# A change to a kernel

A Trainium2 kernel in Tile for eight cores. Each change is traced through the code before it is run; then its result is given, and at the end why.

## The inputs

From the reference program:

~~~python
D_MODEL = 2048
BATCH = 1
SEQ = 256
DEPTH = 1
GRID_W = 64
CTX_LEN = 256
EPS = 1e-6
POOL_GROUPS = 4
POOL_WINDOWS = (2, 4, 8, 16)
POOL_W = D_MODEL // 2
POOL_GC = POOL_W // POOL_GROUPS
POOL_OUT = D_MODEL // POOL_GROUPS
FOUR_GROUPS = 4
FOUR_W = D_MODEL // 2
FOUR_GC = FOUR_W // FOUR_GROUPS
D_SSD = D_MODEL
HEAD_DIM = 64
SSD_HEADS = D_SSD // HEAD_DIM
SSD_GROUPS = 4
HEADS_PER_GROUP = SSD_HEADS // SSD_GROUPS
D_STATE = 128
CONV_W = 5
CHUNK = 128
D_FF = ((8 * D_MODEL // 3 + 255) // 256) * 256
XBC = D_SSD + 2 * SSD_GROUPS * D_STATE
SSD_IN = XBC + 2 * SSD_HEADS
Z_OFF = SSD_IN
POOL_OFF = Z_OFF + D_SSD
FOUR_OFF = POOL_OFF + POOL_W
GATE_OFF = FOUR_OFF + FOUR_W
N_IN = GATE_OFF + 3 * D_MODEL
kernel_name = "hybrid_pool_fourier_ssd_prefix_dit"
_drawn_inputs = setup_float32
def setup_float32(seed: int = 0) -> dict:
    key = jax.random.key(0)
    ks = jax.random.split(key, 26)
    f32 = jnp.float32
    nrm = lambda k, shape, s: jax.random.normal(k, shape, f32) * s
    dt0 = jnp.exp(jax.random.uniform(ks[12], (DEPTH, 2, SSD_HEADS), f32, math.log(1e-3), math.log(1e-1)))
    return {
        "x": nrm(ks[0], (BATCH, SEQ, D_MODEL), 1.0),
        "c": nrm(ks[1], (BATCH, D_MODEL), 1.0),
        "ctx": nrm(ks[2], (BATCH, CTX_LEN, D_MODEL), 1.0),
        "c_ctx": nrm(ks[3], (D_MODEL,), 1.0),
        "w_ada": nrm(ks[4], (DEPTH, D_MODEL, 6 * D_MODEL), 0.5 * D_MODEL ** -0.5),
        "b_ada": nrm(ks[5], (DEPTH, 6 * D_MODEL), 0.01),
        "norm_mix_w": 1.0 + nrm(ks[6], (DEPTH, D_MODEL), 0.05),
        "norm_ffn_w": 1.0 + nrm(ks[7], (DEPTH, D_MODEL), 0.05),
        "w_in": nrm(ks[8], (DEPTH, D_MODEL, N_IN), D_MODEL ** -0.5),
        "conv_w": nrm(ks[9], (DEPTH, CONV_W, XBC), CONV_W ** -0.5),
        "conv_b": nrm(ks[10], (DEPTH, XBC), 0.01),
        "a_log": jnp.log(jax.random.uniform(ks[11], (DEPTH, 2, SSD_HEADS), f32, 1.0, 16.0)),
        "dt_bias": dt0 + jnp.log(-jnp.expm1(-dt0)),
        "d_skip": 1.0 + nrm(ks[13], (DEPTH, SSD_HEADS), 0.1),
        "ssd_norm_w": 1.0 + nrm(ks[14], (DEPTH, D_SSD), 0.05),
        "w_ssd_out": nrm(ks[15], (DEPTH, D_SSD, D_MODEL), D_SSD ** -0.5),
        "w_pool": nrm(ks[16], (DEPTH, POOL_GROUPS, POOL_GC, POOL_OUT), POOL_GC ** -0.5),
        "pool_scale": 1.0 + nrm(ks[17], (DEPTH, D_MODEL), 0.05),
        "w_fourier": nrm(ks[18], (DEPTH, FOUR_W, D_MODEL), FOUR_W ** -0.5),
        "w_out": nrm(ks[19], (DEPTH, D_MODEL, D_MODEL), D_MODEL ** -0.5),
        "w_ffn_gate": nrm(ks[20], (DEPTH, D_MODEL, D_FF), D_MODEL ** -0.5),
        "w_ffn_up": nrm(ks[21], (DEPTH, D_MODEL, D_FF), D_MODEL ** -0.5),
        "w_ffn_down": nrm(ks[22], (DEPTH, D_FF, D_MODEL), D_FF ** -0.5),
        "final_norm_w": 1.0 + nrm(ks[23], (D_MODEL,), 0.05),
    }
def setup_float32(seed=0):
    import zlib
    import numpy as np
    out = dict(_drawn_inputs(seed))
    spreads = {}
    factors = {'ctx': 5.477,
     'c_ctx': 5.234,
     'b_ada': 4.558,
     'norm_mix_w': 3.438,
     'norm_ffn_w': 3.723,
     'conv_b': 59.61,
     'd_skip': 200.0,
     'ssd_norm_w': 23.834,
     'pool_scale': 6.794}
    for name, (base, spread) in spreads.items():
        noise = np.random.default_rng([zlib.crc32(name.encode()), seed]).standard_normal(out[name].shape)
        drawn = base * np.exp(spread * noise) if base else spread * noise
        out[name] = __import__('jax').numpy.asarray(drawn.astype(out[name].dtype))
    for name, factor in factors.items():
        out[name] = (out[name] * factor).astype(out[name].dtype)
    return out
def setup_inputs():
    return {k: jnp.asarray(v).astype(jnp.bfloat16) for k, v in setup_float32(0).items()}
~~~

## The kernel

This version passes the check below. Parts that the changes do not touch are left out, as marked.

~~~python
import numpy as np
import ml_dtypes
from concourse import mybir
import concourse.bass as bass
BF = mybir.dt.bfloat16
F32 = mybir.dt.float32
ACT = mybir.ActivationFunctionType
ALU = mybir.AluOpType
ET = mybir.EngineType
RG = [list(range(8))]
EPS = 1e-6
CORE = ("core_a", "core_b", "hbm")
# ... lines 13 to 21 left out
def _box(n, w):
# ... lines 23 to 25 left out
    m = np.zeros((n, n))
    for r in range(n):
        m[r, lo[r]:hi[r]] = 1.0 / (hi[r] - lo[r])
    return m
def _constants():
    b16 = ml_dtypes.bfloat16
# ... lines 32 to 38 stand in the diff
    cc = np.zeros((8, 128, 2, 512), b16)
    for r in range(8):
        if r % 2 == 0:
            k1, k2, c1, c2 = C, S, C, -S
        else:
            w = (2, 4, 8, 16)[r // 2]
            k1 = (np.kron(_box(4, w), _box(64, w)) - np.eye(256)).T
            k2, c1, c2 = np.zeros((256, 256)), np.eye(256), np.zeros((256, 256))
        kc[r] = np.concatenate([k1, k2], axis=1).reshape(2, 128, 512).transpose(1, 0, 2)
        cc[r] = np.concatenate([c1, c2], axis=1).reshape(2, 128, 512).transpose(1, 0, 2)
    selc = np.zeros((128, 8), np.float32)
# ... lines 50 to 53 left out
def bc(ap, axis, shape):
    return ap.unsqueeze(axis).to_broadcast(shape)
def kernel(tc, ins, outs):
    nc = tc.nc
    PE, V, A, G = nc.tensor, nc.vector, nc.scalar, nc.gpsimd
    out = outs[0]
    tri_c, id_c, kc_c, cc_c, selc_c = [nc.inline_tensor(c, name=n) for c, n in zip(_constants(), ("k_tri", "k_id", "k_kc", "k_cc", "k_selc"))]
    pid = nc.sync.partition_id()
    pidA = nc.scalar.partition_id()
    grp = pid // 2
    grpP = nc.tensor.partition_id() // 2
    loads = []
    held = []
    def after(later, earlier, why):
        tc.add_manual_dep(later.ins, earlier.ins.name, mybir.DependencyInfo(mybir.DependencyClass.Sync, mybir.DependencyReason.DATA), reason=why)
# ... lines 69 to 76 left out
    with tc.tile_pool(name="big", bufs=1) as big, tc.tile_pool(name="sm", bufs=1) as sm, \
            tc.tile_pool(name="ps", bufs=8, space=bass.MemoryType.PSUM) as pp, \
            tc.manual_schedule(engines={ET.PE, ET.SP, ET.DVE, ET.Activation, ET.Pool}):
        def B(name, shape, off, dt=BF):
            return big.tile(shape, dt, name=name, offset=off)
        def T(name, shape, dt=BF, tag=None):
            return sm.tile(shape, dt, name=name, tag=tag or name)
        def PS(name, shape, dt=F32):
            return pp.tile(shape, dt, name=name, tag="bank")
        def mm(o, l, r, start=False, stop=False):
            return PE.matmul(o, l, r, start=start, stop=stop, skip_group_check=True)
        w1 = B("w1", [128, 16, 512], 0)
        wz = B("wz", [128, 16, 256], 16384)
# ... lines 90 to 95 left out
        xraw = B("xraw", [128, 2, 2048], 107520)
        craw = B("craw", [128, 2, 2048], 115712)
        xnT = B("xnT", [128, 16, 512], 123904)
        ada1 = B("ada1", [128, 16, 512], 140288)
        rows = T("rows", [48, 128])
        rowsA = T("rowsA", [16, 128])
        V.memset(rows[:], 0.0)
        cv = T("cv", [128, 2, 16])
        nc.scalar.dma_start(out=cv[:, 0, :], in_=ins["c"][0].rearrange("(p k) -> p k", p=128))
# ... lines 105 to 110 stand in the diff
        nc.scalar.dma_start(out=rowsA[12:14, :], in_=ins["norm_mix_w"][0][bass.ds(pidA * 256, 256)].rearrange("(j p) -> j p", p=128))
        nc.scalar.dma_start(out=rowsA[14:16, :], in_=ins["norm_ffn_w"][0][bass.ds(pidA * 256, 256)].rearrange("(j p) -> j p", p=128))
        small = []
        def ld(out, in_):
            small.append((out, in_))
        def rowld(r0, vec, off, n):
# ... lines 117 to 140 stand in the diff
            load(o, i)
            for _ in range(n):
                if small:
                    a, b = small.pop(0)
                    nc.sync.dma_start(out=a, in_=b)
        kp = lambda ap: ap.rearrange("(k p) n -> p k n", p=128)
        pk = lambda ap: ap.rearrange("(p k) n -> p k n", p=128)
        win = kp(ins["w_in"][0])
        wada = pk(ins["w_ada"][0])
        for tt in range(2):
# ... lines 151 to 160 stand in the diff
        V.memset(ones_m[:], 1.0)
        neghalf = T("neghalf", [128, 2], F32)
        G.memset(neghalf[:], -0.5)
        e8 = T("e8", [128, 8], F32)
        G.memset(e8[:], float(np.e))
        class Exchange:
# ... lines 167 to 171 left out
            def send(self, dst, src, pattern="R p f -> S p R f", how="repeat"):
                sem = self.cc.sems[self.n]
                self.n += 1
                self.open.append((sem, self.cc.remote_dma_broadcast_einops(dst, src, remote_sem=sem, **{how: pattern}), dst))
            def wait(self, n=1):
                for _ in range(n):
                    sem, inc, dst = self.open.pop(0)
                    self.cc.wait_inc(sem, inc, acquire=[dst])
            def close(self):
                self.cm.__exit__(None, None, None)
        def hilo(dst, src):
            V.tensor_copy(dst[:, 0:2], src)
            return V.tensor_tensor(dst[:, 2:4], src, dst[:, 0:2], ALU.subtract)
        adag = T("adag", [128, 8, 8], F32)
# ... lines 186 to 204 stand in the diff
                for kk in range(2):
                    for tt in range(2):
# ... lines 207 to 219 stand in the diff
        V.tensor_copy(colsA[:], colpA[:])
        bada_col = lambda ch: colsA[:, 0:12].rearrange("p (j c) -> p c j", c=6)[:, ch, :]
        rnorm(1, xraw, 1)
        adav = T("adav", [128, 2, 4], F32)
        sc_t = T("sc_t", [128, 2, 2], F32)
        for ch in (1, 0):
            ap1 = PS("ap1", [128, 2, 2])
            for j in range(2):
                for k in range(16):
                    mm(ap1[:, j, :], ada1[:, k, ch * 256 + j * 128:ch * 256 + (j + 1) * 128], cs[:, k, :], start=(j == 0 and k == 0), stop=(k == 15))
            for j in range(2):
                if ch == 1:
# ... lines 232 to 251 stand in the diff
        for h in range(2):
            load(wpf[:, 8 * h:8 * h + 8, :], win[:, 8 * h:8 * h + 8, bass.ds(grp * 256 - (pid % 2) * 1024 + 6208, 256)])
        hT = B("hT", [128, 16, 512], 140288)
        def modulate(c0, v, plan):
            for k in range(16):
                o, i, a, b = hT[:, k, c0:c0 + 256], xnT[:, k, c0:c0 + 256], adat(k, v), adat(k, v + 1)
# ... lines 258 to 261 left out
                    {"V": V, "G": G}[e].tensor_scalar(o, i, a, b, ALU.mult, ALU.add)
        modulate(0, 0, "VVG")
        uT = T("uT", [128, 4, 260])
        uTc = T("uTc", [128, 3, 260])
# ... lines 266 to 268 left out
        def proj(uo, c0, cts):
            n = len(cts)
            p_ = PS("pj", [128, 2, 256])
            for k in range(16):
                for i, ct in enumerate(cts):
                    mm(p_[:, i, :], w1[:, k, ct * 128:(ct + 1) * 128], hT[:, k, c0:c0 + 256], start=(i == 0 and k == 0), stop=(k == 15))
            A.copy(uo[:, cts[0]:cts[0] + n, 2:258], p_[:, 0:n, :])
        dtp = PS("dtp", [128, 4, 8])
        def dtproj(tts):
# ... lines 278 to 307 stand in the diff
        ada2 = []
        def load_wg(i):
            wgs.append(B("wg%d" % i, [128, 16, 256], 57344 + 8192 * i))
            for h in range(2):
                load(wgs[i][:, 8 * h:8 * h + 8, :], win[:, 8 * h:8 * h + 8, bass.ds(pid * 256 + 7232 + 2048 * i, 256)])
# ... lines 313 to 322 left out
        load(wpool[:], ins["w_pool"][0][bass.ds(grp, 1), :, bass.ds((pid % 2) * 256, 256)].rearrange("o (c p) e -> p (o c) e", p=128))
        load(wfour[:], kp(ins["w_fourier"][0]))
        for h in range(2):
            load(wssd[:, 8 * h:8 * h + 8, :], kp(ins["w_ssd_out"][0])[:, 8 * h:8 * h + 8, :])
        load_ada2(2)
        for h in range(2):
# ... lines 329 to 352 stand in the diff
        V.scalar_tensor_tensor(tmp8[:], dtv[:], -1.0, dtv[:], ALU.mult, ALU.min)
        A.activation(tmp8[:], tmp8[:], ACT.Exp)
        A.activation(tmp8[:], tmp8[:], ACT.Ln, bias=1.0)
        V.scalar_tensor_tensor(dtv[:], dtv[:], 0.0, tmp8[:], ALU.max, ALU.add)
        da2 = T("da2", [128, 2, 128], F32)
        G.memset(da2[:], 0.0)
        dac = T("dac", [128, 2, 8], F32)
        for tt in range(2):
# ... lines 361 to 368 left out
        for st in range(2):
            G.tensor_tensor(q4(xk, st), q4(xs, st), bc(brd[:, 16:20], 2, [128, 4, 64]), ALU.mult)
            for d in range(2):
# ... lines 372 to 377 stand in the diff
        mm(rp[64:128, :], da2[:, 1, 64:128], tri[:, 128:384], start=True)
        mm(rp[64:128, 0:128], da2[:, 0, 64:128], tri[:, 256:384], stop=True)
        R = T("R", [128, 256])
        V.tensor_copy(R[:], rp[:])
        V.tensor_tensor(R[32:64, :], rp[32:64, :], R[32:64, :], ALU.subtract)
        V.tensor_tensor(R[96:128, :], rp[96:128, :], R[96:128, :], ALU.subtract)
        cd = PS("cd", [128, 2, 8])
        onesf = tri[:, 128:256]
        mm(cd[:, 0, 0:4], tri[:, 256:384], dac[:, 0, 0:4], start=True)
        mm(cd[:, 0, 0:4], onesf, dac[:, 1, 0:4], stop=True)
        mm(cd[:, 1, 0:4], tri[:, 256:384], dac[:, 1, 0:4], stop=True)
        mm(cd[:, 0, 4:8], tri[:, 0:128], dac[:, 0, 4:8], stop=True)
        mm(cd[:, 1, 4:8], onesf, dac[:, 0, 4:8])
# ... lines 391 to 412 stand in the diff
        nA = T("nA", [128, 2, 8], F32)
        V.tensor_scalar(nA[:], asp[:], -1.0, None, ALU.mult)
        eA = B("eA", [128, 8, 256], 95232)
# ... lines 416 to 422 left out
        db1 = B("db1", [128, 4, 256], 115712, F32)
        CBf0 = T("CBf0", [128, 256])
        CBf1 = T("CBf1", [128, 128])
# ... lines 426 to 431 stand in the diff
                for i in range(2):
                    hd = 4 * d + 2 * hh + i
                    mm(bp[:, i, :], sel[:, hd, :], R[:], start=(i == 0), stop=True)
                for i in range(2):
# ... lines 436 to 440 left out
                    else:
                        V.tensor_scalar(db0[:, h, :], bp[:, i, 0:128], nA[:, 0, hd:hd + 1], 0.0, ALU.add, ALU.min)
                        V.tensor_scalar(db1[:, h, :], bp[:, i, :], nA[:, 1, hd:hd + 1], 0.0, ALU.add, ALU.min)
                A.activation(eA[:, 4 * d + 2 * hh:4 * d + 2 * hh + 2, :], bp[:], ACT.Exp)
                if d == 0 and hh == 0:
                    V.tensor_tensor(wdec[:], wdec[:], dtv[:, 2:4, :], ALU.mult)
                    for dd in range(2):
                        for st in range(2):
# ... lines 449 to 456 stand in the diff
        V.tensor_tensor(CBb1[:], cbp[:, 1, :], tri[:, 128:384], ALU.mult)
        for E_, CB, n in ((Ef0, CBf0, 256), (Ef1, CBf1, 128), (Eb0, CBb0, 128), (Eb1, CBb1, 256)):
            V.tensor_tensor(E_[:], E_[:], bc(CB[:], 1, [128, 4, n]), ALU.mult)
        V.tensor_tensor(eA[:], eA[:], bc(BC[:, 1, :], 1, [128, 8, 256]), ALU.mult)
        Y0 = B("Y0", [128, 8, 260], 107520)
        Y1 = B("Y1", [128, 8, 256], 107520 + 4160)
        Fg = B("Fg", [128, 8, 2, 256], 115840)
        Bg = T("Bg", [128, 8, 2])
# ... lines 465 to 474 stand in the diff
        uf = B("uf", [128, 2, 256], 129024)
        p_ = PS("pf", [128, 2, 256])
        for tt in range(2):
            for k in range(16):
                mm(p_[:, tt, :], hT[:, k, tt * 128:(tt + 1) * 128], wpf[:, k, :], start=(tt == 0 and k == 0), stop=(k == 15))
        A.copy(uf[:], p_[:])
# ... lines 481 to 487 left out
        def gates(i):
            p_ = PS("gt", [128, 2, 256])
# ... lines 490 to 495 left out
        first = True
        for pr in range(2):
            for st in range(2):
                mm(yp[:, pr, st * 128:(st + 1) * 128], xk[:, st, pr * 128:(pr + 1) * 128], ident[:], start=first)
                first = False
        for pr in range(2):
            for i in range(2):
# ... lines 503 to 505 left out
                mm(o, xd[0][:, 0, hc], Ef0[:, h, :])
                mm(o[:, 128:256], xd[0][:, 1, hc], Ef1[:, h, :])
                mm(o[:, 0:128], xd[1][:, 0, hc], Eb0[:, h, :])
# ... lines 509 to 528 stand in the diff
                mm(ssp[:, tt:tt + 1], sq[:, j, tt * 128:(tt + 1) * 128], ones_c[:], start=(tt == 0 and j == 0), stop=(j == 1))
        hilo(y0[:, 256:260], ssp[:])
        xb.send(Y0[:], y0[:])
        xb.send(Y1[:], y1[:])
        fp = PS("fp", [128, 2, 256])
        for o in range(2):
            for ct in range(2):
                for i in range(2):
                    mm(fp[:, o, :], cc_[:, ct, i * 256 + o * 128:i * 256 + (o + 1) * 128], gf[:, ct, i * 256:(i + 1) * 256], start=(o == 0 and ct == 0 and i == 0), stop=(ct == 1 and i == 1))
# ... lines 538 to 558 stand in the diff
        V.tensor_scalar(ssg[:], ssg[:], 0.25 / 512, EPS, ALU.mult, ALU.add)
        G.tensor_tensor(ssg[:].rearrange("p g t -> p (g t)"), ssg[:].rearrange("p g t -> p (g t)"), neghalf[:, 0:1].to_broadcast([128, 8]), ALU.pow)
        xb.wait(2)
        xb.close()
        dg8 = T("dg8", [128, 8, 128])
        V.tensor_tensor(dg8[:], bc(ident[:], 1, [128, 8, 128]), bc(ssg[:].rearrange("p g t -> p (g t)"), 2, [128, 8, 128]), ALU.mult)
        gates(2)
        rb = T("rb", [128, 4, 256], tag="cs4")
        for i in range(2):
            p_ = PS("rbp", [128, 2, 256])
            mm(p_[:].rearrange("p a b -> p (a b)"), ones_m[:], dg8[:, 4 * i:4 * i + 4, :].rearrange("p a b -> p (a b)"), start=True, stop=True)
            A.copy(rb[:, 2 * i:2 * i + 2, :], p_[:])
        ppl = PS("ypl", [128, 2, 256])
        for j in range(2):
            for ct in range(2):
                mm(ppl[:, j, :], wpool[:, ct, j * 128:(j + 1) * 128], Fg[:, bass.ds(grpP * 2 + 1, 1), ct, :].rearrange("p o t -> p (o t)"), start=(j == 0 and ct == 0), stop=(ct == 1))
        pfo = PS("yfo", [128, 2, 256])
        for j in range(2):
            for r in range(8):
# ... lines 578 to 584 stand in the diff
            V.tensor_tensor(yn[:, 2 * g:2 * g + 2, 1, :], Y1[:, 2 * g:2 * g + 2, :], bc(rb[:, g, :], 1, [128, 2, 256]), ALU.mult)
        V.scalar_tensor_tensor(ypl[:], th[:, 0], 1.0, ypl[:], ALU.add, ALU.mult)
        yfo = T("yfo_s", [128, 2, 256], F32)
        V.scalar_tensor_tensor(yfo[:], th[:, 1], 1.0, pfo[:], ALU.add, ALU.mult)
        V.tensor_tensor(ypl[:], ypl[:], yfo[:], ALU.add)
        gus = [B("gu%d" % q, [128, 4, 1408], 11264 * q) for q in range(4)]
# ... lines 591 to 601 left out
        D0 = B("D0", [128, 8, 256], 124032)
        D1 = B("D1", [128, 8, 260], 128128)
# ... lines 604 to 607 left out
        for j in range(2):
            for k in range(16):
                mm(ysp[j][:], wssd[:, k, j * 128:(j + 1) * 128], yn[:, k // 2, k % 2, :], start=(k == 0), stop=(k == 15))
            V.scalar_tensor_tensor(m32s[:, j, :], th[:, 2, j, :], 1.0, ysp[j][:], ALU.add, ALU.mult)
            held[:] = [V.tensor_tensor(mb[:, j, :], m32s[:, j, :], ypl[:, j, :], ALU.add)]
            xcd.send(C_[j][:], mb[:, j, :])
        xcd.wait(2)
        wdn = B("wdn", [128, 6, 2048], 45056)
# ... lines 616 to 621 stand in the diff
        for j in range(2):
            for tt in range(2):
                PE.transpose(xTp[:, j, tt * 128:(tt + 1) * 128], xown[:, tt, j * 128:(j + 1) * 128], ident[:])
        xT = T("xT", [128, 2, 256])
        A.copy(xT[:], xTp[:])
        bfp = PS("bfp", [128, 11])
        def bias_part(ms):
            for m in ms:
                for k in range(16):
                    mm(bfp[:, m:m + 1], gu(k, m), Bg[:, k // 2, k % 2:k % 2 + 1], start=(m == 0 and k == 0), stop=(k == 15))
# ... lines 632 to 636 left out
        xn32 = T("xn32", [128, 2, 256], F32, tag="dg")
        xhi = T("xhi", [128, 2, 256], tag="xc")
        xlo = T("xlo", [128, 2, 256], tag="xs")
        sq2 = T("sq2", [128, 2, 256], tag="sz")
        s0 = T("s0", [128, 256])
        s1 = T("s1", [128, 260])
        for j in range(2):
            V.scalar_tensor_tensor(xn32[:, j, :], olp[j][:], gm[:, j:j + 1], xT[:, j, :], ALU.mult, ALU.add)
            V.tensor_scalar((s0, s1)[j][:, 0:256], xn32[:, j, :], Af[:, j:j + 1], None, ALU.mult)
# ... lines 646 to 651 stand in the diff
                mm(ssp2[:, tt:tt + 1], sq2[:, j, tt * 128:(tt + 1) * 128], ones_c[:], start=(tt == 0 and j == 0), stop=(j == 1))
        held[:] = [hilo(s1[:, 256:260], ssp2[:])]
        xcd.send(D1[:], s1[:])
        xcd.wait(2)
        xcd.close()
        for q in range(3, 5):
# ... lines 658 to 680 stand in the diff
        G.tensor_tensor(sst[:], sst[:], neghalf[:], ALU.pow)
        dgr = T("dgr", [128, 2, 128])
        V.tensor_tensor(dgr[:], bc(ident[:], 1, [128, 2, 128]), bc(sst[:], 2, [128, 2, 128]), ALU.mult)
        rb2p = PS("rb2p", [128, 256])
# ... lines 685 to 692 stand in the diff
        for q in (5, 0, 1, 2, 3, 4):
            g_, u_, s_ = gsc[q % 2], usc[q % 2], sil[q % 2]
# ... lines 695 to 701 left out
            else:
                V.tensor_tensor(g_[:], acc[ga][:, gb, :], rb2[:], ALU.mult)
                A.activation(s_[0:64, :], g_[0:64, :], ACT.Silu, bias=bfs[0:64, 5:6])
                V.tensor_scalar(u_[64:128, :], g_[64:128, :], bfs[64:128, 5:6], None, ALU.add)
                V.tensor_copy(u_[0:64, :], u_[64:128, :])
                V.tensor_tensor(hid[0:64, 5, :], u_[0:64, :], s_[0:64, :], ALU.mult)
        def down(part, jj, s2, tt, qs, p_, first, nj):
            for i in range(2):
# ... lines 710 to 717 stand in the diff
        part1 = [B("part1%d" % j, [128, 8, 1, 128], 144576 + 2048 * j) for j in range(2)]
        E0 = B("E0", [128, 8, 2, 128], 132288)
        E1 = [B("E1%d" % j, [128, 8, 1, 128], 136384 + 2048 * j) for j in range(2)]
        pre = [PS("dn", [128, 2, 2, 128]) for _ in range(2)]
        for s2 in range(2):
            down(part0, 0, s2, 0, (5, 0, 1, 2, 3), pre[s2], True, 2)
        for s2 in range(4):
            if s2 < 2:
                p_ = pre[s2]
                down(part0, 0, s2, 0, (4,), p_, False, 2)
            else:
                p_ = PS("dn", [128, 2, 2, 128])
                down(part0, 0, s2, 0, (5, 0, 1, 2, 3, 4), p_, True, 2)
            evac(s2, part0, p_, s2)
# ... lines 732 to 764 stand in the diff
            rf = T("rf%d" % tt, [128, 1], F32)
            V.tensor_reduce(rf[:], F_[:, :, 256:258], axis=mybir.AxisListType.XY, op=ALU.add)
            V.tensor_scalar(rf[:], rf[:], 1.0 / 2048, EPS, ALU.mult, ALU.add)
            G.tensor_tensor(rf[:], rf[:], neghalf[:, 0:1], ALU.pow)
            o_ = B("o%d" % tt, [128, 8, 256], 115840 + 4096 * tt)
            for h in range(2):
                a = 4 * h
# ... lines 772 to 781 stand in the diff
~~~

## The check

Each version is built for the chip and then run in the instruction-level simulator with its race detector on. The run must end, and the outputs must be finite and agree with the reference within bounds. A version can fail by a data race, a semaphore race, a deadlock, NaN or inf, wrong values, a read of memory that it has not written, or a refusal by the build. The simulator fills memory that was never written with NaN and refuses most reads of bytes that still belong to an earlier tile. Tile gives a tile its slot at its first write; tiles of one tag take their slots in the order in which the code first writes them, while other ready work may be reordered; a deadlock over slots is found when the kernel is built.

## Change 1, to the kernel above

~~~diff
--- before.py
+++ after.py
@@ -32,7 +32,7 @@
     t = np.arange(128)
     U = (t[:, None] <= t[None, :]).astype(np.float32)
     L = (t[:, None] >= t[None, :]).astype(np.float32)
-    tri = np.concatenate([U, np.ones((128, 128), np.float32), L, np.eye(128, dtype=np.float32)], axis=1)
+    tri = np.concatenate([U, np.ones((128, 128), np.float32), L], axis=1).astype(b16)
     a = 2 * np.pi * np.outer(np.arange(256), np.arange(256)) / 256
     C, S = np.cos(a) / 16, np.sin(a) / 16
     kc = np.zeros((8, 128, 2, 512), b16)
@@ -105,6 +105,10 @@
         nc.scalar.dma_start(out=cv[:, 1, :], in_=ins["c_ctx"].rearrange("(p k) -> p k", p=128))
         ident = T("ident", [128, 128])
         nc.scalar.dma_start(out=ident[:], in_=id_c[:])
+        ones_c = T("ones_c", [128, 1])
+        V.memset(ones_c[:], 1.0)
+        warm = T("warm", [128, 1])
+        A.activation(warm[:], ones_c[:], ACT.Silu)
         bada = ins["b_ada"][0].rearrange("(c n) -> c n", c=6)
         for j in range(2):
             nc.scalar.dma_start(out=rowsA[6 * j:6 * j + 6, :], in_=bada[:, bass.ds(pidA * 256 + j * 128, 128)])
@@ -117,24 +121,26 @@
             ld(rows[r0:r0 + n, :], vec[bass.ds(off, n * 128)].rearrange("(j p) -> j p", p=128))
         brow = T("brow", [1, 288])
         V.memset(brow[0:1, 16:32], 0.0)
+        cbrow = T("cbrow", [1, 384])
         for ct in range(4):
             off = pid * 256 + ct * 128 if ct < 2 else 2048 + (ct - 2) * 512 + grp * 128
             ld(rows[16 + 5 * ct:21 + 5 * ct, :], ins["conv_w"][0][:, bass.ds(off, 128)])
             if ct >= 2:
                 rowld(36 + ct, ins["conv_b"][0], off, 1)
-        rowld(40, ins["ssd_norm_w"][0], pid * 256, 2)
-        rowld(42, ins["pool_scale"][0], pid * 256, 2)
+        ld(cbrow[0:1, 0:256], ins["conv_b"][0][bass.ds(pid * 256, 256)].unsqueeze(0))
+        ld(cbrow[0:1, 256:384], ins["conv_b"][0][bass.ds(2048 + grp * 128, 128)].unsqueeze(0))
         for i, n in enumerate(("dt_bias", "a_log")):
             ld(brow[0:1, 8 * i:8 * i + 8], ins[n][0][:, bass.ds(pid * 4, 4)].unsqueeze(0))
         ld(brow[0:1, 16:20], ins["d_skip"][0][bass.ds(pid * 4, 4)].unsqueeze(0))
         ld(brow[0:1, 32:288], ins["final_norm_w"][bass.ds(pid * 256, 256)].unsqueeze(0))
-        cbrow = T("cbrow", [1, 384])
-        ld(cbrow[0:1, 0:256], ins["conv_b"][0][bass.ds(pid * 256, 256)].unsqueeze(0))
-        ld(cbrow[0:1, 256:384], ins["conv_b"][0][bass.ds(2048 + grp * 128, 128)].unsqueeze(0))
+        rows2 = T("rows2", [4, 128])
+        ld(rows2[0:2, :], ins["ssd_norm_w"][0][bass.ds(pid * 256, 256)].rearrange("(j p) -> j p", p=128))
+        ld(rows2[2:4, :], ins["pool_scale"][0][bass.ds(pid * 256, 256)].rearrange("(j p) -> j p", p=128))
         selc = T("selc", [128, 8])
         ld(selc[:], selc_c[:])
-        tri = T("tri", [128, 512], F32)
-        ld(tri[:], tri_c[:])
+        trib = T("trib", [128, 384])
+        ld(trib[:], tri_c[:])
+        tri = T("tri", [128, 384], F32)
         kc = T("kc", [128, 2, 512], tag="cs4")
         cc_ = T("cc", [128, 2, 512], tag="cc")
         def load2(o, i, n=2):
@@ -151,10 +157,8 @@
             load(xraw[:, tt, :], ins["x"][0][tt * 128:(tt + 1) * 128, :])
         for ch in (1, 0):
             for h in range(2):
-                load2(ada1[:, 8 * h:8 * h + 8, ch * 256:(ch + 1) * 256], wada[:, 8 * h:8 * h + 8, bass.ds(ch * 2048 + pid * 256, 256)], 2 * (ch == 0))
+                load2(ada1[:, 8 * h:8 * h + 8, ch * 256:(ch + 1) * 256], wada[:, 8 * h:8 * h + 8, bass.ds(ch * 2048 + pid * 256, 256)], 2)
         load2(w1[:, 0:8, 0:256], win[:, 0:8, bass.ds(pid * 256, 256)])
-        ones_c = T("ones_c", [128, 1])
-        V.memset(ones_c[:], 1.0)
         ones_r = T("ones_r", [1, 128])
         V.memset(ones_r[:], 1.0)
         ones_m = T("ones_m", [128, 128])
@@ -186,19 +190,17 @@
         xa = Exchange(adag[:])
         cs = T("cs", [128, 16, 2])
         A.activation(cs[:].rearrange("p k v -> p v k"), cv[:], ACT.Silu)
-        ss = T("ss", [128, 4], F32)
+        ss = T("ss", [128, 4, 2], F32)
         junk = B("junk", [128, 2048], 57344)
         junk2 = B("junk2", [128, 2048], 61440)
         rst = T("rst", [128, 4], F32)
-        def sumsq(i, raw, tt, on_act):
-            if on_act:
-                A.activation(junk2[:], raw[:, tt, :], ACT.Square, accum_out=ss[:, i:i + 1])
-            else:
-                V.scalar_tensor_tensor(junk[:], raw[:, tt, :], 1.0, raw[:, tt, :], ALU.mult, ALU.mult, accum_out=ss[:, i:i + 1])
+        def sumsq(i, raw, tt):
+            V.scalar_tensor_tensor(junk[:, 0:960], raw[:, tt, 0:960], 1.0, raw[:, tt, 0:960], ALU.mult, ALU.mult, accum_out=ss[:, i, 0:1])
+            A.activation(junk2[:, 0:1088], raw[:, tt, 960:2048], ACT.Square, accum_out=ss[:, i, 1:2])
         def rnorm(i, raw, tt):
-            V.tensor_scalar(rst[:, i:i + 1], ss[:, i:i + 1], 1.0 / 2048, EPS, ALU.mult, ALU.add)
+            V.tensor_scalar(rst[:, i:i + 1], ss[:, i, 0:1], ss[:, i, 1:2], 2048 * EPS, ALU.add, ALU.add)
             G.tensor_tensor(rst[:, i:i + 1], rst[:, i:i + 1], neghalf[:, 0:1], ALU.pow)
-            V.tensor_scalar(raw[:, tt, :], raw[:, tt, :], rst[:, i:i + 1], None, ALU.mult)
+            V.tensor_scalar(raw[:, tt, :], raw[:, tt, :], rst[:, i:i + 1], float(np.sqrt(2048.0)), ALU.mult, ALU.mult)
         def xpose(raw, c0):
             for k2 in range(8):
                 tp = PS("tp", [128, 2, 256], BF)
@@ -207,13 +209,14 @@
                         k = 2 * k2 + kk
                         PE.transpose(tp[:, kk, tt * 128:(tt + 1) * 128], raw[:, tt, k * 128:(k + 1) * 128], ident[:])
                 dst = xnT[:, 2 * k2:2 * k2 + 2, c0:c0 + 256]
-                if k2 % 2 == 0:
-                    V.tensor_copy(dst, tp[:])
+                if k2 in (1, 4, 6):
+                    A.copy(dst, tp[:])
                 else:
-                    A.copy(dst, tp[:])
-        sumsq(0, xraw, 0, False)
-        sumsq(1, xraw, 1, True)
+                    last = V.tensor_copy(dst, tp[:])
+            return last
+        sumsq(0, xraw, 0)
         rnorm(0, xraw, 0)
+        sumsq(1, xraw, 1)
         colpA = PS("colpA", [128, 16], BF)
         PE.transpose(colpA[:], rowsA[:], ident[0:16, 0:16])
         colsA = T("colsA", [128, 16], F32)
@@ -232,20 +235,21 @@
                     V.tensor_scalar(sc_t[:, j, :], ap1[:, j, :], bada_col(1)[:, j:j + 1], 1.0, ALU.add, ALU.add)
                     V.tensor_scalar(adav[:, j, 0::2], sc_t[:, j, :], colsA[:, 12 + j:13 + j], None, ALU.mult)
                 else:
-                    held[:] = [V.tensor_scalar(adav[:, j, 1::2], ap1[:, j, :], bada_col(0)[:, j:j + 1], None, ALU.add)]
+                    V.tensor_scalar(adav[:, j, 1::2], ap1[:, j, :], bada_col(0)[:, j:j + 1], None, ALU.add)
             if ch == 1:
-                xpose(xraw, 0)
+                xdone = xpose(xraw, 0)
         xa.send(adag[:], adav[:].rearrange("p j v -> p (j v)"))
         xa.wait()
         xa.close()
         adat = lambda k, v: adag[:, k // 2, 4 * (k % 2) + v:4 * (k % 2) + v + 1]
         load2(w1[:, 8:16, 0:256], win[:, 8:16, bass.ds(pid * 256, 256)])
+        held[:] = [xdone]
         for tt in range(2):
             load2(craw[:, tt, :], ins["ctx"][0][tt * 128:(tt + 1) * 128, :])
+        load2(w1[:, :, 256:384], win[:, :, bass.ds(grp * 128 + 2048, 128)], 9)
         wdt = T("wdt", [128, 16, 8])
         for d in range(2):
             load2(wdt[:, :, 4 * d:4 * d + 4], win[:, :, bass.ds(pid * 4 + 3072 + 32 * d, 4)], 4)
-        load2(w1[:, :, 256:384], win[:, :, bass.ds(grp * 128 + 2048, 128)], 9)
         load2(w1[:, :, 384:512], win[:, :, bass.ds(grp * 128 + 2560, 128)])
         for h in range(2):
             load(wz[:, 8 * h:8 * h + 8, :], win[:, 8 * h:8 * h + 8, bass.ds(pid * 256 + 3136, 256)])
@@ -278,30 +282,35 @@
             for tt in tts:
                 for k in range(16):
                     mm(dtp[:, tt, :], hT[:, k, tt * 128:(tt + 1) * 128], wdt[:, k, :], start=(tt == 0 and k == 0), stop=(k == 15))
-        sumsq(2, craw, 0, True)
-        sumsq(3, craw, 1, True)
         proj(uT, 0, [0, 1])
-        dtproj((0, 1))
-        rnorm(2, craw, 0)
-        rnorm(3, craw, 1)
         colp = PS("colp", [128, 48], BF)
         PE.transpose(colp[:], rows[:], ident[0:48, 0:48])
         cols = T("cols", [128, 48], F32)
         V.tensor_copy(cols[:], colp[:])
-        bcp = PS("bcp", [128, 288])
-        mm(bcp[:], ones_r[:], brow[:], start=True, stop=True)
-        brd = T("brd", [128, 288], F32)
-        V.tensor_copy(brd[:, 0:20], bcp[:, 0:20])
-        A.copy(brd[:, 32:288], bcp[:, 32:288])
-        diag = T("diag", [128, 20, 128], tag="dg")
-        for i in range(10):
-            V.tensor_scalar(diag[:, i, :], ident[:], cols[:, 16 + i:17 + i], None, ALU.mult)
+        diag = T("diag", [128, 15, 128], tag="dg")
+        def mkdiag(a, b):
+            for i in range(a, b):
+                V.tensor_scalar(diag[:, i, :], ident[:], cols[:, 16 + i:17 + i], None, ALU.mult)
+        mkdiag(0, 10)
+        sumsq(2, craw, 0)
+        rnorm(2, craw, 0)
+        sumsq(3, craw, 1)
+        rnorm(3, craw, 1)
+        def conv_t(uo, dst):
+            p_ = PS("cvp", [128, 2, 256])
+            for tt in range(2):
+                mm(p_[:, tt, :], ones_r[:], cbrow[0:1, 0:256], start=(tt == 0))
+            for tt in range(2):
+                for ct in range(2):
+                    for tap in range(5):
+                        mm(p_[:, tt, ct * 128:(ct + 1) * 128], uo[:, ct, tap + tt * 128:tap + tt * 128 + 128], diag[:, 5 * ct + tap, :], stop=(ct == 1 and tap == 4))
+            A.activation(dst[:], p_[:], ACT.Silu)
+        xs = T("xs", [128, 2, 256], tag="xs")
+        xc = T("xc", [128, 2, 256], tag="xc")
+        conv_t(uT, xs)
+        proj(uT, 0, [2])
         xpose(craw, 256)
-        nega = T("nega", [128, 8], F32)
         modulate(256, 2, "VAVVG")
-        G.tensor_tensor(nega[:], e8[:], brd[:, 8:16], ALU.pow)
-        sel = B("sel", [128, 8, 128], 123904)
-        G.tensor_copy(sel[:], bc(selc[:], 2, [128, 8, 128]))
         load(kc[:], kc_c[bass.ds(pid, 1)].rearrange("o p a b -> p (o a) b"))
         load(cc_[:], cc_c[bass.ds(pid, 1)].rearrange("o p a b -> p (o a) b"))
         wgs = []
@@ -329,24 +338,33 @@
             load(wout[:, 8 * h:8 * h + 8, :], kp(ins["w_out"][0])[:, 8 * h:8 * h + 8, :])
         xown = T("xown", [128, 2, 256])
         load(xown[:], ins["x"][0].rearrange("(a p) d -> p a d", p=128)[:, :, bass.ds(pid * 256, 256)])
-        def conv_t(uo, dst):
-            p_ = PS("cvp", [128, 2, 256])
-            first = True
-            for tt in range(2):
-                mm(p_[:, tt, :], ones_r[:], cbrow[0:1, 0:256], start=first)
-                first = False
-                for ct in range(2):
-                    for tap in range(5):
-                        mm(p_[:, tt, ct * 128:(ct + 1) * 128], uo[:, ct, tap + tt * 128:tap + tt * 128 + 128], diag[:, 5 * ct + tap, :], stop=(ct == 1 and tap == 4))
-            A.activation(dst[:], p_[:], ACT.Silu)
-        xs = T("xs", [128, 2, 256], tag="xs")
-        xc = T("xc", [128, 2, 256], tag="xc")
-        conv_t(uT, xs)
-        proj(uT, 0, [2])
-        for i in range(10, 20):
-            V.tensor_scalar(diag[:, i, :], ident[:], cols[:, 16 + i:17 + i], None, ALU.mult)
+        bcp = PS("bcp", [128, 288])
+        mm(bcp[:], ones_r[:], brow[:], start=True, stop=True)
+        brd = T("brd", [128, 288], F32)
+        V.tensor_copy(brd[:, 0:20], bcp[:, 0:20])
+        A.copy(brd[:, 32:288], bcp[:, 32:288])
+        nega = T("nega", [128, 8], F32)
+        G.tensor_tensor(nega[:], e8[:], brd[:, 8:16], ALU.pow)
+        sel = B("sel", [128, 8, 128], 123904)
+        G.tensor_copy(sel[:], bc(selc[:], 2, [128, 8, 128]))
+        G.tensor_copy(tri[:], trib[:])
+        mkdiag(10, 15)
+        def conv_col(e, ct, acc):
+            w = lambda tap: cols[:, 16 + 5 * ct + tap:17 + 5 * ct + tap]
+            e.tensor_scalar(acc[:], uT[:, ct, 0:256], w(0), 0.0, ALU.mult, ALU.add)
+            for tap in range(1, 5):
+                src = uT[:, ct, tap:tap + 256]
+                if e is V:
+                    V.scalar_tensor_tensor(acc[:], src, w(tap), acc[:], ALU.mult, ALU.add)
+                else:
+                    G.tensor_scalar(gtmp[:], src, w(tap), 0.0, ALU.mult, ALU.add)
+                    G.tensor_tensor(acc[:], acc[:], gtmp[:], ALU.add)
+        gtmp = T("gtmp", [128, 256], F32)
+        accB = T("accB", [128, 256], F32)
+        accC = T("accC", [128, 256], F32)
+        conv_col(G, 2, accB)
         proj(uTc, 256, [0, 1])
-        dtproj((2, 3))
+        dtproj((0, 1, 2, 3))
         dtv = T("dtv", [128, 4, 8], F32)
         tmp8 = T("tmp8", [128, 4, 8], F32)
         V.tensor_tensor(dtv[:], dtp[:], bc(brd[:, 0:8], 1, [128, 4, 8]), ALU.add)
@@ -372,6 +390,19 @@
                 G.tensor_tensor(q4(xd[d], st), q4(xs, st), bc(dtv[:, st, 4 * d:4 * d + 4], 2, [128, 4, 64]), ALU.mult)
         proj(uTc, 256, [2])
         proj(uT, 0, [3])
+        conv_col(V, 3, accC)
+        conv_t(uTc, xc)
+        Bc = T("Bc", [128, 2, 128])
+        p_ = PS("bct", [128, 2, 128])
+        for tt in range(2):
+            mm(p_[:, tt, :], ones_r[:], cbrow[0:1, 256:384], start=(tt == 0))
+        for tt in range(2):
+            for tap in range(5):
+                mm(p_[:, tt, :], uTc[:, 2, tap + tt * 128:tap + tt * 128 + 128], diag[:, 10 + tap, :], stop=(tap == 4))
+        A.activation(Bc[:], p_[:], ACT.Silu)
+        BC = T("BC", [128, 2, 256])
+        for i, acc in enumerate((accB, accC)):
+            A.activation(BC[:, i, :], acc[:], ACT.Silu, bias=cols[:, 38 + i:39 + i])
         rp = PS("rp", [128, 256])
         mm(rp[0:64, :], da2[:, 0, 0:64], tri[:, 0:256], start=True)
         mm(rp[0:64, 128:256], da2[:, 1, 0:64], tri[:, 0:128], stop=True)
@@ -391,22 +422,12 @@
         mm(cd[:, 1, 4:8], tri[:, 0:128], dac[:, 1, 4:8], stop=True)
         wdec = T("wdec", [128, 2, 8], F32)
         V.tensor_tensor(wdec[:], cd[:], dac[:], ALU.subtract)
-        conv_t(uTc, xc)
-        BC = T("BC", [128, 2, 256])
-        p_ = PS("bcc", [128, 2, 256])
-        for i in range(2):
-            for tap in range(5):
-                mm(p_[:, i, :], diag[:, 10 + 5 * i + tap, :], uT[:, 2 + i, tap:tap + 256], start=(i == 0 and tap == 0), stop=(tap == 4))
-        for i in range(2):
-            A.activation(BC[:, i, :], p_[:, i, :], ACT.Silu, bias=cols[:, 38 + i:39 + i])
-        Bc = T("Bc", [128, 2, 128])
-        p_ = PS("bct", [128, 2, 128])
-        for tt in range(2):
-            mm(p_[:, tt, :], ones_r[:], cbrow[0:1, 256:384], start=(tt == 0))
-            for tap in range(5):
-                mm(p_[:, tt, :], uTc[:, 2, tap + tt * 128:tap + tt * 128 + 128], diag[:, 10 + tap, :], stop=(tap == 4))
-        A.activation(Bc[:], p_[:], ACT.Silu)
         A.activation(wdec[:], wdec[:], ACT.Exp)
+        zp = PS("zp", [128, 2, 256])
+        def zproj(j):
+            for k in range(16):
+                mm(zp[:, j, :], wz[:, k, j * 128:(j + 1) * 128], hT[:, k, 0:256], start=(j == 0 and k == 0), stop=(k == 15))
+        zproj(0)
         asp = PS("asp", [128, 2, 8])
         for st in range(2):
             mm(asp[:, st, :], R[:, st * 128:(st + 1) * 128], selc[:], start=(st == 0), stop=True)
@@ -426,6 +447,8 @@
         CBb0 = T("CBb0", [128, 128])
         CBb1 = T("CBb1", [128, 256])
         cbp = PS("cbp", [128, 2, 256])
+        for st in range(2):
+            mm(cbp[:, st, :], BC[:, 0, st * 128:(st + 1) * 128], BC[:, 1, :], start=(st == 0), stop=True)
         for d in range(2):
             for hh in range(2):
                 bp = PS("bp", [128, 2, 256])
@@ -449,8 +472,6 @@
                             G.tensor_tensor(q4(xw[dd], st), q4(xc, st), bc(wdec[:, st, 4 * dd:4 * dd + 4], 2, [128, 4, 64]), ALU.mult)
             for E_, D_ in (((Ef0, df0), (Ef1, df1)), ((Eb0, db0), (Eb1, db1)))[d]:
                 A.activation(E_[:], D_[:], ACT.Exp)
-        for st in range(2):
-            mm(cbp[:, st, :], BC[:, 0, st * 128:(st + 1) * 128], BC[:, 1, :], start=(st == 0), stop=True)
         V.tensor_tensor(CBf0[:], cbp[:, 0, :], tri[:, 0:256], ALU.mult)
         V.tensor_tensor(CBf1[:], cbp[:, 1, 128:256], tri[:, 0:128], ALU.mult)
         V.tensor_tensor(CBb0[:], cbp[:, 0, 0:128], tri[:, 256:384], ALU.mult)
@@ -465,10 +486,7 @@
         fl = lambda t_: t_[:].rearrange("p r c t -> p r (c t)")
         xb = Exchange(Y0[:], Y1[:], fl(Fg), Bg[:])
         tz = T("tz", [128, 2, 256])
-        zp = PS("zp", [128, 2, 256])
-        for j in range(2):
-            for k in range(16):
-                mm(zp[:, j, :], wz[:, k, j * 128:(j + 1) * 128], hT[:, k, 0:256], start=(j == 0 and k == 0), stop=(k == 15))
+        zproj(1)
         A.activation(tz[:], zp[:], ACT.Tanh, scale=0.5)
         sz = T("sz", [128, 2, 256], tag="sz")
         V.scalar_tensor_tensor(sz[:], tz[:], 1.0, zp[:], ALU.add, ALU.mult)
@@ -509,20 +527,37 @@
                 mm(o, xd[1][:, 1, hc], Eb1[:, h, :])
                 mm(o, hst[:, 0, hc], eA[:, h, :])
                 mm(o, hst[:, 1, hc], eA[:, 4 + h, :], stop=True)
+        colp2 = PS("colp2", [128, 4], BF)
+        PE.transpose(colp2[:], rows2[:], ident[0:4, 0:4])
+        cols2 = T("cols2", [128, 4], F32)
+        V.tensor_copy(cols2[:], colp2[:])
         yz = T("yz", [128, 2, 256])
         V.tensor_tensor(yz[:], yp[:], sz[:], ALU.mult)
         sq = T("sq", [128, 2, 256])
         V.tensor_tensor(sq[:], yz[:], yz[:], ALU.mult)
         y0 = T("y0", [128, 260])
         y1 = T("y1", [128, 256])
-        V.tensor_scalar(y0[:, 0:256], yz[:, 0, :], cols[:, 40:41], 0.5, ALU.mult, ALU.mult)
-        V.tensor_scalar(y1[:], yz[:, 1, :], cols[:, 41:42], 0.5, ALU.mult, ALU.mult)
+        V.tensor_scalar(y0[:, 0:256], yz[:, 0, :], cols2[:, 0:1], 0.5, ALU.mult, ALU.mult)
+        V.tensor_scalar(y1[:], yz[:, 1, :], cols2[:, 1:2], 0.5, ALU.mult, ALU.mult)
         gf = B("gf", [128, 2, 512], 132096)
         for ct in range(2):
             p_ = PS("gp", [128, 512])
             for tt in range(2):
                 mm(p_[:], uf[:, tt, ct * 128:(ct + 1) * 128], kc[:, tt, :], start=(tt == 0), stop=(tt == 1))
             A.copy(gf[:, ct, :], p_[:])
+        av = T("av", [128, 4, 2], F32)
+        def ada_part(i):
+            p2 = PS("ap2", [128, 2])
+            for j in range(2):
+                for k in range(16):
+                    mm(p2[:, j:j + 1], ada2[i][:, k, j * 128:(j + 1) * 128], cs[:, k, 0:1], start=(j == 0 and k == 0), stop=(k == 15))
+            V.tensor_tensor(av[:, i, :], p2[:], bada_col((3, 4, 2, 5)[i]), ALU.add)
+        ada_part(0)
+        bfo = T("bfo", [128, 2])
+        V.tensor_copy(bfo[:], av[:, 0, :])
+        ada_part(1)
+        Af = T("Af", [128, 2], F32)
+        V.scalar_tensor_tensor(Af[:], av[:, 1, :], 1.0, colsA[:, 14:16], ALU.add, ALU.mult)
         ssp = PS("ssp", [128, 2])
         for tt in range(2):
             for j in range(2):
@@ -538,21 +573,8 @@
         f0 = T("f0", [128, 2, 256])
         A.copy(f0[:], fp[:])
         xb.send(fl(Fg), f0[:].rearrange("p c t -> p (c t)"))
-        av = T("av", [128, 4, 2], F32)
-        def ada_part(i):
-            p2 = PS("ap2", [128, 2])
-            for j in range(2):
-                for k in range(16):
-                    mm(p2[:, j:j + 1], ada2[i][:, k, j * 128:(j + 1) * 128], cs[:, k, 0:1], start=(j == 0 and k == 0), stop=(k == 15))
-            V.tensor_tensor(av[:, i, :], p2[:], bada_col((3, 4, 2, 5)[i]), ALU.add)
-        ada_part(0)
-        bfo = T("bfo", [128, 2])
-        V.tensor_copy(bfo[:], av[:, 0, :])
         xb.send(Bg[:], bfo[:])
         xb.wait(2)
-        ada_part(1)
-        Af = T("Af", [128, 2], F32)
-        V.scalar_tensor_tensor(Af[:], av[:, 1, :], 1.0, colsA[:, 14:16], ALU.add, ALU.mult)
         gates(1)
         ssg = T("ssg", [128, 4, 2], F32)
         V.tensor_reduce(ssg[:], Y0[:, :, 256:260].rearrange("p (g c) (h t) -> p g t c h", c=2, h=2), axis=mybir.AxisListType.XY, op=ALU.add)
@@ -578,7 +600,7 @@
                 mm(pfo[:, j, :], wfour[:, r, j * 128:(j + 1) * 128], Fg[:, 2 * (r // 2), r % 2, :], start=(j == 0 and r == 0), stop=(r == 7))
         ypl = T("ypl_s", [128, 2, 256], F32)
         for j in range(2):
-            A.activation(ypl[:, j, :], ppl[:, j, :], ACT.Copy, scale=cols[:, 42 + j:43 + j])
+            A.activation(ypl[:, j, :], ppl[:, j, :], ACT.Copy, scale=cols2[:, 2 + j:3 + j])
         yn = B("yn", [128, 8, 2, 256], 132288)
         for g in range(4):
             V.tensor_tensor(yn[:, 2 * g:2 * g + 2, 0, :], Y0[:, 2 * g:2 * g + 2, 0:256], bc(rb[:, g, :], 1, [128, 2, 256]), ALU.mult)
@@ -616,6 +638,7 @@
         ada_part(2)
         gm = T("gm", [128, 2], F32)
         V.tensor_scalar(gm[:], av[:, 2, :], 0.5, None, ALU.mult)
+        G.memset(wdn[64:128, 5, :], 0.0)
         for q in range(3):
             load(wdn[:, q, :], ins["w_ffn_down"][0][q * 128:(q + 1) * 128, :])
         xTp = PS("xTp", [128, 2, 256], BF)
@@ -646,6 +669,12 @@
             A.activation(sq2[:, j, :], xn32[:, j, :], ACT.Square)
             if j == 0:
                 xcd.send(D0[:], s0[:])
+        V.tensor_copy(xhi[:], xn32[:])
+        G.tensor_tensor(xlo[:], xn32[:], xhi[:], ALU.subtract)
+        gu5 = B("gu5", [128, 16, 128], 95232)
+        for q in range(4):
+            V.tensor_copy(gu5[:, 4 * q:4 * q + 4, :].rearrange("p k (a c) -> p k a c", a=2), gus[q][:].rearrange("p k (a c) -> p k a c", a=2)[:, :, :, 640:704])
+        bias_part((6, 7, 8, 9, 10, 5))
         ssp2 = PS("ssp2", [128, 2])
         for tt in range(2):
             for j in range(2):
@@ -658,23 +687,18 @@
             load(wdn[:, q, :], ins["w_ffn_down"][0][q * 128:(q + 1) * 128, :])
         load(wdn[0:64, 5, :], ins["w_ffn_down"][0][640:704, :])
         load_ada2(3)
-        V.tensor_copy(xhi[:], xn32[:])
-        G.tensor_tensor(xlo[:], xn32[:], xhi[:], ALU.subtract)
-        gu5 = B("gu5", [128, 16, 128], 95232)
-        for q in range(4):
-            V.tensor_copy(gu5[:, 4 * q:4 * q + 4, :].rearrange("p k (a c) -> p k a c", a=2), gus[q][:].rearrange("p k (a c) -> p k a c", a=2)[:, :, :, 640:704])
-        bias_part((6, 7, 8, 9, 10, 5))
         bfs = T("bfs", [128, 11], F32)
         V.tensor_copy(bfs[:], bfp[:])
         acc = [PS("acc%d" % i, [128, 2, 256]) for i in range(6)]
         order = [5, 0, 6, 1, 7, 2, 8, 3, 9, 4, 10]
         slot = {m: (i // 2, i % 2) for i, m in enumerate(order)}
-        def ffn_half(j, D):
-            for i, m in enumerate(order):
+        def ffn(j, D, rs):
+            for m in order:
                 a_, b_ = slot[m]
-                for r in range(8):
+                for r in rs:
                     mm(acc[a_][:, b_, :], gu(2 * r + j, m), D[:, r, 0:256], start=(j == 0 and b_ == 0 and r == 0), stop=(j == 1 and r == 7))
-        ffn_half(0, D0)
+        for q in range(4):
+            ffn(0, D0, (2 * q, 2 * q + 1))
         sst = T("sst", [128, 2], F32)
         V.tensor_reduce(sst[:], D1[:, :, 256:260].rearrange("p r (h t) -> p t r h", h=2), axis=mybir.AxisListType.XY, op=ALU.add)
         V.tensor_scalar(sst[:], sst[:], 1.0 / 2048, EPS, ALU.mult, ALU.add)
@@ -685,8 +709,9 @@
         mm(rb2p[:], ones_m[:], dgr[:].rearrange("p a b -> p (a b)"), start=True, stop=True)
         rb2 = T("rb2", [128, 256])
         A.copy(rb2[:], rb2p[:])
-        ffn_half(1, D1)
+        ffn(1, D1, range(8))
         hid = B("hid", [128, 6, 256], 148672)
+        V.memset(hid[64:128, 5, :], 0.0)
         gsc = [B("gsc%d" % i, [128, 256], 151744 + 1024 * i, F32) for i in range(2)]
         usc = [B("usc%d" % i, [128, 256], 153792 + 1024 * i, F32) for i in range(2)]
         sil = [B("sil%d" % i, [128, 256], 155840 + 1024 * i, F32) for i in range(2)]
@@ -710,8 +735,7 @@
                 for j in range(nj):
                     et = 2 * (2 * s2 + i) + (j if nj == 2 else jj)
                     for q in qs:
-                        kk = 128 if q < 5 else 64
-                        mm(p_[:, i, j, :], wdn[0:kk, q, et * 128:(et + 1) * 128], hid[0:kk, q, tt * 128:(tt + 1) * 128], start=(first and i == 0 and j == 0 and q == qs[0]), stop=(q == 4))
+                        mm(p_[:, i, j, :], wdn[:, q, et * 128:(et + 1) * 128], hid[:, q, tt * 128:(tt + 1) * 128], start=(first and i == 0 and j == 0 and q == qs[0]), stop=(q == 4))
         def evac(n, part, p_, s2):
             (V.tensor_copy if n % 2 == 0 else A.copy)(part[:, 2 * s2:2 * s2 + 2], p_[:])
         part0 = B("part0", [128, 8, 2, 128], 140480)
@@ -732,33 +756,29 @@
         F_s = [B("F%d" % tt, [128, 8, 258], 107520 + 4160 * tt) for tt in range(2)]
         xe = Exchange(fl(E0), fl(E1[0]), fl(E1[1]), F_s[0][:], F_s[1][:])
         xe.send(fl(E0), fl(part0), "R p S t -> S p R t", "rearrange")
-        for jj in range(2):
-            for s2 in range(4):
-                p_ = PS("dn", [128, 2, 1, 128])
-                down(part1[jj], jj, s2, 1, (5, 0, 1, 2, 3, 4), p_, True, 1)
-                evac(s2, part1[jj], p_, s2)
-            xe.send(fl(E1[jj]), fl(part1[jj]), "R p S t -> S p R t", "rearrange")
-            if jj == 0:
-                ada_part(3)
-                dgf = T("dgf", [128, 2, 128])
-                for j in range(2):
-                    V.tensor_scalar(dgf[:, j, :], ident[:], av[:, 3, j:j + 1], None, ALU.mult)
-        def reduce_rows(tt):
+        def residual(tt):
             ts_ = slice(tt * 128, (tt + 1) * 128)
             xf = PS("xf", [128, 2, 128])
             for j in range(2):
                 mm(xf[:, j, :], xhi[:, j, ts_], ident[:], start=(j == 0))
                 mm(xf[:, j, :], xlo[:, j, ts_], ident[:])
-            for j in range(2):
-                for r in range(8):
-                    mm(xf[:, j, :], E0[:, r, j, :] if tt == 0 else E1[j][:, r, 0, :], dgf[:, j, :], stop=(r == 7))
+            return xf
+        def add_partials(tt, xf, j):
+            for r in range(8):
+                mm(xf[:, j, :], E0[:, r, j, :] if tt == 0 else E1[j][:, r, 0, :], dgf[:, j, :], stop=(r == 7))
+        def send_rows(tt, xf):
             fo = T("fo%d" % tt, [128, 258])
             ss4 = T("ss4_%d" % tt, [128, 1], F32)
-            A.activation(sq2[:, 0, :], xf[:].rearrange("p a b -> p (a b)"), ACT.Square, accum_out=ss4[:])
-            V.tensor_tensor(fo[:, 0:256], xf[:].rearrange("p a b -> p (a b)"), brd[:, 32:288], ALU.mult)
+            flat = xf[:].rearrange("p a b -> p (a b)")
+            A.activation(sq2[:, 0, :], flat, ACT.Square, accum_out=ss4[:])
+            V.tensor_tensor(fo[:, 0:256], flat, brd[:, 32:288], ALU.mult)
             V.tensor_copy(fo[:, 256:257], ss4[:])
             V.tensor_tensor(fo[:, 257:258], ss4[:], fo[:, 256:257], ALU.subtract)
             xe.send(F_s[tt][:], fo[:])
+        def reduce_rows(tt, xf):
+            for j in range(2):
+                add_partials(tt, xf, j)
+            send_rows(tt, xf)
         def finish(tt):
             ts_ = slice(tt * 128, (tt + 1) * 128)
             F_ = F_s[tt]
@@ -772,10 +792,28 @@
                 V.tensor_scalar(o_[:, a:a + 3, :], F_[:, a:a + 3, 0:256], rf[:], None, ALU.mult)
                 A.activation(o_[:, a + 3:a + 4, :], F_[:, a + 3:a + 4, 0:256], ACT.Copy, scale=rf[:])
                 nc.sync.dma_start(out=out[0, ts_, a * 256:(a + 4) * 256], in_=o_[:, a:a + 4, :].rearrange("p a c -> p (a c)"))
-        xe.wait(3)
-        reduce_rows(0)
-        reduce_rows(1)
-        xe.wait(2)
+        for jj in range(2):
+            for s2 in range(4):
+                p_ = PS("dn", [128, 2, 1, 128])
+                down(part1[jj], jj, s2, 1, (5, 0, 1, 2, 3, 4), p_, True, 1)
+                evac(s2, part1[jj], p_, s2)
+            xe.send(fl(E1[jj]), fl(part1[jj]), "R p S t -> S p R t", "rearrange")
+            if jj == 0:
+                ada_part(3)
+                dgf = T("dgf", [128, 2, 128])
+                for j in range(2):
+                    V.tensor_scalar(dgf[:, j, :], ident[:], av[:, 3, j:j + 1], None, ALU.mult)
+                xf0 = residual(0)
+                xe.wait(1)
+                reduce_rows(0, xf0)
+                xf1 = residual(1)
+        xe.wait(1)
+        add_partials(1, xf1, 0)
+        xe.wait(1)
+        add_partials(1, xf1, 1)
+        send_rows(1, xf1)
+        xe.wait(1)
+        finish(0)
+        xe.wait(1)
+        finish(1)
         xe.close()
-        finish(0)
-        finish(1)
~~~

### Trace

1. Hunks in order.
 - Constants: `tri` becomes bf16, 384 wide.
 - Head: `ones_c` moves up; `warm` and a Silu are added.
 - Small loads: `cbrow` moves up, `rows2` takes norm and pool scales, `trib` is staged into `tri`.
 - `ada1` loads: pop 2 each.
 - Norm: `ss` gets a second column; `sumsq` is split over V and A.
 - `xpose` returns its last V copy; `held` becomes `[xdone]`; `wdt` and `w1` loads swap.
 - Conv: `diag` shrinks to 15 and `mkdiag` is split; `conv_t` moves; `conv_col` works on G and V with `gtmp`, `accB`, `accC`; `dtproj` runs once.
 - `Bc`/`BC` move before `rp`; `zp` is split; `cbp` matmuls move ahead of the `bp` loop.
 - `cols2`; `ada_part(0)` and `(1)` move ahead of `ssp`.
 - FFN: `wdn` and `hid` tails are zeroed, `bias_part` moves, `ffn` takes row lists, K becomes 128 throughout.
 - Tail: `reduce_rows` is split, and the `xe` sends and waits are interleaved.

2. Do all small loads get issued? Entries: 4 `conv_w`, 2 `conv_b`, 2 `cbrow`, 2 for `dt_bias`/`a_log`, 1 `d_skip`, 1 final norm, 2 `rows2`, `selc`, `trib` = 16. Pops: four `ada1` calls × 2 = 8, first half of `w1` 2, second half 2, two `craw` loads 4, for a total of 16. The last pop comes at the second `craw` load, before `PE.transpose(colp...)` and before `G.tensor_copy(tri[:], trib[:])`. Closed. Rows 40 to 47 of `rows` stay zero from the memset, and the columns of `cols` made from them are no longer read: `cols` 40 to 43 are replaced by `cols2` 0 to 3.

3. Columns 384:512 of `tri` are gone. The printed uses reach 384 at most (`tri[:, 128:384]`, `tri[:, 256:384]`). Lines 361 to 368 and 416 to 422 are left out and cannot be checked.

4. Norm: `rst = (s0 + s1 + 2048*EPS)^-0.5`, then the row is scaled by `rst * sqrt(2048)`. This equals `(mean + EPS)^-0.5`. The split 960 + 1088 = 2048 covers each row; `junk` and `junk2` are separate buffers. The values agree.

5. PSUM flags in `conv_t`: tt=0 starts, which clears the bank's bits; tt=1's bias matmul finds clear bits in columns 256:512 and overwrites; the taps then add. The Trainium skill's PSUM page states that rule: a write without the first flag overwrites where the bit is clear. `Bc` and `dtproj((0,1,2,3))` have the same shape. `zproj(0)` starts the bank and `zproj(1)` lands on columns 256:512 with clear bits. `zp`, `cbp`, `asp` and one or two `bp` are live together, below eight banks on the printed lines.

6. `conv_col(G, 2, accB)`: `uT[:, 2, :]` comes from `proj(uT, 0, [2])`, which precedes it; `uT[:, 3, :]` comes from `proj(uT, 0, [3])` just before the V call. G touches only SBUF (`uT`, `cols`, `gtmp`, `accB`), each instruction staying in its own partitions. Taps 0 to 4 use windows `tap:tap + 256`, the same as the removed matmuls. `diag` 10 to 14 are made before the `Bc` matmuls. `diag` 15 to 19 have no reader left.

7. SBUF growth: three 1024-byte accumulators, `trib` 768, `rows2` 256, less 512 from `tri` and 1280 from `diag`. That is near 2.3 KB; the total cannot be formed from the printed lines.

8. FFN: with K=128 for q=5, rows 64:128 of `wdn[:, 5]` and `hid[:, 5]` are both zeroed (`G.memset(wdn[64:128, 5, :], 0.0)`, `V.memset(hid[64:128, 5, :], 0.0)`), so the added products are 0 × 0. The last wdn load fills rows 0:64 only. `ffn(0, D0, (2q, 2q+1))` begins with r=0 and sets start for each even slot once; the odd slot of a bank follows in `order`, so its bits are clear. D0 data for r=2..7 arrives by later calls and adds. `bias_part` reads `gu5`, written just above it. These close.

9. The tail: does each `xe.wait(1)` wait for the buffer read after it? `send` does `self.open.append((sem, ..., dst))` and `wait` does `sem, inc, dst = self.open.pop(0)`; the list is first in, first out, in code order of the sends. Running the code:
 - `xe.send(fl(E0), ...)`: open = [E0].
 - jj=0: send E1[0]: open = [E0, E1[0]].
 - Inside `if jj == 0`: `xe.wait(1)` pops E0; `reduce_rows(0, xf0)` reads E0, then `send_rows` does `xe.send(F_s[0][:], fo[:])`: open = [E1[0], F0].
 - jj=1: send E1[1]: open = [E1[0], F0, E1[1]].
 - `xe.wait(1)` pops E1[0]; `add_partials(1, xf1, 0)` reads E1[0], matched.
 - `xe.wait(1)` pops F0, not E1[1].
 - `add_partials(1, xf1, 1)` reads `E1[1][:, r, 0, :]` for r=0..7, while E1[1] is still open.

10. Could something else order that read? The removed code did `xe.wait(3)` before either reduction, with the sends in the order E0, E1[0], E1[1], so E1[1] was covered. In the new code its semaphore is waited on only at the fourth call, after `send_rows(1, xf1)`. F0's arrival does not cover it: each core sends F0 before E1[1]. The local send of E1[1] reads `part1[1]`; other cores write this core's E1[1]. The next wait with `acquire=[dst]` on E1[1] comes after the reading matmuls, so no edge points from it to them.

11. What the read meets: bytes 138432 to 140480 (136384 + 2048) lie inside `yn` at 132288, 8192 bytes long, so they were written earlier in the kernel and need not be NaN. The Exchange constructor, lines 167 to 171, is left out; it receives `fl(E1[1])` before any send, and whether it also hands over ownership of the bytes is not shown. What the printed lines do show is a remote write and a PE read of E1[1] with no wait between them.

12. Remaining waits: the fourth pops E1[1], then `finish(0)` reads F0, already waited on; the fifth pops F1 before `finish(1)`. Five sends meet five waits, and every core sends E0 before waiting on it, so no hang follows.

13. Forecast: the one fault found is the mismatch between pop order and use. It is there on every schedule, since the read of E1[1] is ordered by no wait. The race detector should report a remote write against a matmul read. Stale ownership or wrong values are later or less certain forms of the same fault.

Verdict before the run: it fails with a data race (chance of passing: 4 in 100).

### Result

The version read memory that it had not written, or went out of bounds.

~~~text
concourse.bass_interp.WorkerFailure: Worker process crashed during simulation: 2 (exit code 1), 3 (exit code 1), 6 (exit code 1)
Worker 2 raised RuntimeError: Attempt to read data for sbuf tensor E11_1862 (id: 154) accessed memory that's potentially conflicting with
- yn_1260 (line 81, id: 115)
(The other workers' errors are in this exception's `raised`, and on stderr.)
~~~

## Trying a fix

Steps 9 to 11 already found this. `E11_1862` is `E1[1]`, at 138432; `yn_1260` spans 132288 to 140480. The second of the last four `xe.wait(1)` calls acquires `F_s[0]`, so `add_partials(1, xf1, 1)` reads bytes still recorded as `yn`'s.

~~~diff
--- before.py
+++ after.py
@@ -810,8 +810,7 @@
         xe.wait(1)
         add_partials(1, xf1, 0)
-        xe.wait(1)
+        xe.wait(2)
         add_partials(1, xf1, 1)
         send_rows(1, xf1)
-        xe.wait(1)
         finish(0)
         xe.wait(1)
~~~

`xe.wait(2)` takes `F_s[0]` and `E1[1]` off the queue before the second `add_partials`, and the last wait still takes `F_s[1]`: five sends, five waits. A wait only declares a count, so acquiring `F_s[0]` early holds no engine and closes no cycle. No tile or bank is added. The remaining risk is a fault in the new tail or in the numbers that this read hid; the run had already come this far, which makes one unlikely. Chance of passing: 88 in 100.

The patched version passed the check.

The run confirms that acquiring E1[1] before `add_partials(1, xf1, 1)` removes the refusal, that the five sends still meet five waits, and that no further fault stops the check; the patched version was not run on a chip. The patch cures the fault. It takes back no part of the change, since declaring the wait for F_s[0] early holds no engine.

## Why change 1 failed

One rule decides the case: a wait only declares a count, and this core's later accesses of its `acquire=[dst]` buffers wait for it. A declaration that comes after the matmuls holds none of them. Before the change, `xe.wait(3)` stood ahead of both reductions and no F_s send came between the three partial sends, so every read was covered.

A chip would be harmed too: the Trainium skill's DMA page says only the full semaphore increment shows that data has landed, so PE could sum stale values.

The trace in hindsight. Steps 9 and 10 reached the cause; step 13 chose the wrong symptom: "The race detector should report a remote write against a matmul read." Step 11 had already computed that E1[1] lies inside `yn`, but noted only that the bytes "need not be NaN" and left open whether their ownership had been handed over; step 13 then put stale ownership among the "later or less certain forms". The check itself points the other way: the simulator "refuses most reads of bytes that still belong to an earlier tile". A read before the remote write meets that refusal, so it was the first report to expect where PE runs ahead of the peers.

The missing order is also a race by the code, but no run shows the race detector's verdict on it.

To carry over. When sends and waits on one first-in, first-out list are interleaved anew, list the sends in code order and check that each received buffer is popped before the first read of it; a pop may come earlier than its read. If an unacquired buffer shares bytes with an earlier tile, a read that runs before the data arrives can meet the simulator's refusal of that tile's bytes ahead of a race report.
